# A change to a kernel

A Trainium2 kernel in raw Bass. Each change is traced through the code before it is run; then its result is given, and at the end why.

## The inputs

From the reference program:

~~~python
D_MODEL = 1024
BATCH = 1
SEQ = 512
DEPTH = 1
DEC_BATCH = 8
DEC_SEQ = 1
PAST_LEN = 2048
PAGE_SIZE = 128
MIX_WIDTH = D_MODEL
HEAD_DIM = 64
ATTN_WIDTH = MIX_WIDTH // 2
N_Q_HEADS = ATTN_WIDTH // HEAD_DIM
N_KV_HEADS = 2
GQA_GROUP = N_Q_HEADS // N_KV_HEADS
KV_WIDTH = N_KV_HEADS * HEAD_DIM
WINDOW = 128
GM_WIDTH = MIX_WIDTH - ATTN_WIDTH
GM_GROUPS = 4
GM_DIM = GM_WIDTH // GM_GROUPS
CHUNK = 128
D_FF = 2816
PLE_DIM = 256
IN_COLS = ATTN_WIDTH + 2 * KV_WIDTH + 2 * GM_WIDTH
SPLITS = (ATTN_WIDTH, ATTN_WIDTH + KV_WIDTH, ATTN_WIDTH + 2 * KV_WIDTH,
          ATTN_WIDTH + 2 * KV_WIDTH + GM_WIDTH)
RMS_EPS = 1e-6
LN_EPS = 1e-5
ATTN_SCALE = HEAD_DIM ** -0.5
kernel_name = "hymba_swa_sink_gmlp_macaron_step"
_drawn_inputs = setup_inputs
def setup_inputs(seed: int = 0) -> dict:
    key = jax.random.key(seed)
    ks = iter(jax.random.split(key, 40))
    f32 = jnp.float32
    L, D, F = DEPTH, D_MODEL, D_FF
    def nrm(shape, scale):
        return jax.random.normal(next(ks), shape, f32) * scale
    def gain(shape):
        return 1.0 + nrm(shape, 0.05)
    return {
        "x_prompt": nrm((BATCH, SEQ, D), 1.0),
        "x_sample": nrm((DEC_BATCH, DEC_SEQ, D), 1.0),
        "cache_k_win": nrm((L, DEC_BATCH, WINDOW, N_KV_HEADS, HEAD_DIM), 1.0),
        "cache_v_win": nrm((L, DEC_BATCH, WINDOW, N_KV_HEADS, HEAD_DIM), 1.0),
        "p_prompt": nrm((L, BATCH, SEQ, PLE_DIM), 1.0),
        "p_sample": nrm((L, DEC_BATCH, DEC_SEQ, PLE_DIM), 1.0),
        "g_ffn1": gain((L, D)),
        "w1_ffn1": nrm((L, D, F), D ** -0.5),
        "w3_ffn1": nrm((L, D, F), D ** -0.5),
        "w2_ffn1": nrm((L, F, D), F ** -0.5),
        "g_mix": gain((L, D)),
        "w_in": nrm((L, D, IN_COLS), D ** -0.5),
        "b_in": nrm((L, IN_COLS), 0.02),
        "attn_sinks": nrm((L, N_Q_HEADS), 0.5),
        "gm_ln_g": gain((L, GM_WIDTH)),
        "gm_ln_b": nrm((L, GM_WIDTH), 0.02),
        "gm_w_s": nrm((L, GM_GROUPS, CHUNK, CHUNK), CHUNK ** -0.5),
        "gm_b_s": 1.0 + nrm((L, GM_GROUPS, CHUNK), 0.1),
        "w_out": nrm((L, MIX_WIDTH, D), MIX_WIDTH ** -0.5),
        "b_out": nrm((L, D), 0.02),
        "g_ffn2": gain((L, D)),
        "w1_ffn2": nrm((L, D, F), D ** -0.5),
        "w3_ffn2": nrm((L, D, F), D ** -0.5),
        "w2_ffn2": nrm((L, F, D), F ** -0.5),
        "g_ple": gain((L, D)),
        "w_ple_gate": nrm((L, D, D), D ** -0.5),
        "w_ple_proj": nrm((L, PLE_DIM, D), PLE_DIM ** -0.5),
        "g_final": gain((D,)),
    }
def setup_inputs(seed=0):
    import zlib
    import numpy as np
    out = dict(_drawn_inputs(seed))
    spreads = {}
    factors = {'attn_sinks': 8.0, 'gm_ln_b': 2.855, 'b_out': 3.337, 'g_ffn2': 3.458, 'g_ple': 169.957}
    for name, (base, spread) in spreads.items():
        noise = np.random.default_rng([zlib.crc32(name.encode()), seed]).standard_normal(out[name].shape)
        drawn = base * np.exp(spread * noise) if base else spread * noise
        out[name] = __import__('jax').numpy.asarray(drawn.astype(out[name].dtype))
    for name, factor in factors.items():
        out[name] = (out[name] * factor).astype(out[name].dtype)
    return out
~~~

## The kernel

This version passes the check below. Parts that the changes do not touch are left out, as marked.

~~~python
import collections
from contextlib import ExitStack
import concourse.bass as bass
from concourse import mybir
F32 = mybir.dt.float32
F32R = mybir.dt.float32r
I32 = mybir.dt.int32
ALU = mybir.AluOpType
ACT = mybir.ActivationFunctionType
AX_X = mybir.AxisListType.X
P = 128
D, FF, PLE = 1024, 2816, 256
TP, TS = 512, 8
T = TP + TS
HALF = T // 2
NB = TP // P
KD, KF, KP = D // P, FF // P, PLE // P
HD, NQ, NKV, GQ = 64, 8, 2, 4
GM, GG = 512, 4
# ... lines 20 to 29 left out
Y_BANKS = (1, 0, (4, 2), (7, 5), 3)
ROW_BANK = 6
TOKEN_BANK = (5, 3)
N_WHOLE = KD - 3
N_TOKEN = 2
CUT = N_TOKEN * P
ROW0, ROW = N_WHOLE * P, (KD - N_WHOLE) * P
# ... lines 37 to 41 left out
N_IN = 14
# ... lines 43 to 59 left out
H_SLOT = (2, 3, 0, 1, 2, 3, 0, 1, 2, 3, 0)
# ... lines 61 to 71 left out
N_STD = 8
# ... lines 73 to 80 left out
def ffn_steps():
    loads = ffn_loads()
    steps = []
# ... lines 84 to 100 left out
    def put(n, place, *what):
        at[(n, place)] = at.get((n, place), []) + list(what)
# ... lines 103 to 110 left out
    for n, (kind, p, i) in enumerate(UNITS):
# ... lines 112 to 124 left out
        kind, p, i = UNITS[n]
# ... lines 126 to 186 left out
def last_keys(s):
    if s == 0:
        return [("in", u) for u in range(N_IN)]
    return [("gate", 0), ("proj", 0), ("proj", 1)] + [("gate", m) for m in range(1, KD)]
def weight_plan(steps):
# ... lines 192 to 204 left out
        for key in (last_keys(0) + [("out", m) for m in range(KD)] if s == 0 else last_keys(1)):
# ... lines 206 to 209 left out
    def tile(key, s_, parts=1):
# ... lines 211 to 217 left out
    for s in range(2):
        half = 1
        for kind, *arg in ffn_loads():
# ... lines 221 to 233 left out
            elif kind == "last":
# ... lines 235 to 243 left out
                tile(last_keys(s)[0], (MIX_SLOTS, LAST_SLOTS)[s][0])
            else:
                for r, t in enumerate(arg[0]):
                    key = ("up", s, t)
# ... lines 248 to 250 left out
        if s == 0:
            keys = last_keys(0) + [("out", m) for m in range(KD)]
# ... lines 253 to 255 left out
        else:
            for n, key in enumerate(last_keys(1)[1:], 1):
                tile(key, LAST_SLOTS[n])
    return done, cell, slot, free, raw, index
def mixer_steps():
    extra = {
        (1, 3): [("stat_sum",)],
        (1, 4): [("cache_turn",)],
# ... lines 264 to 272 stand in the diff
        (9, 7): [("s_copy",)],
        (10, 2): [("s_turn",)],
        (10, 3): [("s_max",)],
# ... lines 276 to 278 left out
        (11, 4): [("s_pt",), ("norm_stats", 3), ("norm_sums",)],
# ... lines 280 to 282 left out
        (12, 4): [("spatial", 0), ("gm", 0)],
        (12, 6): [("gm_lo", 0)],
        (12, 7): [("spatial", 1)],
        (13, 0): [("gm", 1)],
        (13, 2): [("gm_lo", 1)],
        (13, 4): [("spatial", 2)],
        (13, 6): [("gm", 2)],
    }
    def put(u, k, *stages):
        extra[(u, k)] = list(stages) + extra.get((u, k), [])
    for u, name in enumerate(IN_ORDER[:-1]):
        if name[0] == "g":
# ... lines 295 to 301 stand in the diff
        put(u + 1, 1, ("p_scale", i))
        put(u + 1, 3, ("p_turn", i, 0))
        put(u + 1, 5, ("p_turn", i, 1))
        put(u + 1, 7, ("values", i))
        put(u + 2, 2, ("o_take", i))
    steps = []
    for u in range(14):
        for k in range(KD):
            steps += extra.pop((u, k), [])
            steps.append(("gemm", u, k))
# ... lines 312 to 318 stand in the diff
    steps = mixer_steps()
    ffn = ffn_steps()
    done, cell, slot, free, raw, index = weight_plan(ffn)
    with ExitStack() as ctx:
# ... lines 323 to 342 left out
        ones = sb("ones", [P, P])
# ... lines 344 to 354 left out
                w_raw = sb("w_raw", [P, 14, 512], scope=under)
            wl = sb("w_lo", [P, 14, 512], F32R, s)
# ... lines 357 to 377 left out
        with ExitStack() as s:
# ... lines 379 to 389 left out
            mix_hi = sb("mix_hi", [P, 8, T], F32R, s)
# ... lines 391 to 394 left out
            ws_t = sb("ws_t", [P, GG, P], scope=s)
            bs_all = sb("bs_all", [P, GG, P], scope=s)
# ... lines 397 to 402 left out
            with ExitStack() as early:
                ws_rows = sb("ws_rows", [P, GG, P], scope=early)
            sp = sb("sp", [P, T], scope=s)
            sps = (sp, diag)
            s_p = sb("s_p", [64, W + 1], scope=s)
# ... lines 408 to 413 stand in the diff
            st = sb("st", [P, 32], scope=s)
            bn = sb("bn", [P, NB + 1, GG, 6], scope=s)
            mv = sb("mv", [P, NB + 1, 2], scope=s)
            w00 = sb("w00", [TS, GG], scope=s)
            w00_diag = sb("w00_diag", [TS, GG, TS], scope=s)
# ... lines 419 to 425 left out
            s_sp = sb("s_sp", [P, GG, TS], scope=s)
# ... lines 427 to 442 left out
        ps = ctx.enter_context(nc.psum_tensor("ps", [P, 8, 512], F32))
        raw_in = [sem(f"raw_in{i}") for i in range(10)]
        w_hi_ready, w_lo_ready = sem("w_hi_ready"), sem("w_lo_ready")
# ... lines 446 to 454 left out
        x_ready = sem("x_ready")
# ... lines 456 to 470 left out
        w_negated, last_lo, out_lo = sem("w_negated"), sem("last_lo"), sem("out_lo")
        next_lo = sem("next_lo")
# ... lines 473 to 482 left out
        ws_turned, ws_taken, ws_ready = sem("ws_turned"), sem("ws_taken"), sem("ws_ready")
        g_turned, g_taken = sem("g_turned"), sem("g_taken")
        kv_turned, kv_taken = sem("kv_turned"), sem("kv_taken")
        ws_summed, bs_ready = sem("ws_summed"), sem("bs_ready")
# ... lines 487 to 495 left out
        gm_ready, gm_hi, gm_lo = sem("gm_ready"), sem("gm_hi"), sem("gm_lo")
# ... lines 497 to 509 left out
        xf_ready = sem("xf_ready")
        y_turned = sem("y_turned")
        y_ready, y_right_ready = [sem(f"y_ready{b}") for b in range(NB + 1)], sem("y_right_ready")
        out_done = sem("out_done")
# ... lines 514 to 538 left out
        def w_part(s, n, k_half, m):
            kind, p, i = UNITS[n]
            if kind == "up":
# ... lines 542 to 550 left out
        def slot_read(s, p):
            before = [q for q in range(p) if H_SLOT[q] == H_SLOT[p]]
            if not before:
                return done[("up", s, N_STD - 1)]
# ... lines 555 to 559 left out
        def flat(ap):
            return ap.rearrange("p a t -> p (a t)")
        def banks(first, step):
# ... lines 563 to 574 stand in the diff
                                                  and key not in next_first)}
        def lo_wait(eng, key):
            if key in by_pool:
# ... lines 578 to 580 left out
            elif key in first_out:
                eng.wait_ge(out_lo, first_out.index(key) + 1)
            elif key in next_first:
                eng.wait_ge(next_lo, next_first.index(key) + 1)
            elif key in first_up:
                eng.wait_ge(up_lo, first_up.index(key) + 1)
            elif key in late_gates:
                eng.wait_ge(gate_lo, late_gates.index(key) + 1)
            else:
                i = summed.index(key)
                eng.wait_ge(lo_in[i % 2], 16 * (i // 2 + 1))
        def std_source(key):
            if key[0] == "up":
# ... lines 594 to 605 left out
        def std_key(s, arg):
            kind, *rest = arg
            if kind == "next":
                return last_keys(s)[rest[0]]
            return (kind, s, *rest)
# ... lines 611 to 619 left out
        def _(sp_):
# ... lines 621 to 683 left out
            for r0, name in ((C_LNG, "gm_ln_g"), (C_LNB, "gm_ln_b")):
                sp_.dma_start(rows[r0:r0 + GG, :], a[name][0].rearrange("(k p) -> k p", p=P)).then_inc(rows_in, 16)
            load_ffn(0, 2)
            def store_windows():
                sp_.wait_ge(kv_taken, 4)
                sp_.dma_start(o["v_win_prompt"][0, 0].rearrange("w h d -> w (h d)"), v_rows[:, NB - 1, :]
                              ).then_inc(out_done, 16)
                sp_.dma_start(o["k_win_prompt"][0, 0].rearrange("w h d -> w (h d)"), k_rows[:, 0, :]
                              ).then_inc(out_done, 16)
                sp_.dma_start(o["v_win_sample"][0, :, W - 1].rearrange("b h d -> b (h d)"), v_rows[0:TS, NB, :]
                              ).then_inc(out_done, 16)
                sp_.dma_start(o["k_win_sample"][0, :, W - 1].rearrange("b h d -> b (h d)"), k_rows[0:TS, 1, :]
                              ).then_inc(out_done, 16)
            def load_mixer():
# ... lines 698 to 713 left out
                for dst, src in ((o["k_win_sample"], a["cache_k_win"]), (o["v_win_sample"], a["cache_v_win"])):
                    sp_.dma_start(dst[0, :, 0:W - 1].rearrange("b w h d -> b (w h d)"),
                                  src[0, :, 1:W].rearrange("b w h d -> b (w h d)")).then_inc(out_done, 16)
# ... lines 717 to 745 left out
            sp_.wait_ge(out_done, 16 * 8)
# ... lines 747 to 750 left out
            for key in last_keys(1)[1:]:
                if key == ("gate", 4):
# ... lines 753 to 762 stand in the diff
            sp_.wait_ge(y_ready[NB], 1)
            sp_.dma_start(o["y_sample"].rearrange("b t (k c) -> k (b t) c", k=KD), y_s[:]).then_inc(out_done, 16)
            sp_.wait_ge(out_done, 16 * 14)
        @block.scalar
        def _(act):
            def split_hi(key):
                act.wait_ge(raw_in[slot[key]], raw[key])
                nc.scalar.activation(w_at(wh, key), w_at(w_raw, key), ACT.Copy).then_inc(w_hi_ready, 1)
                if key in summed:
                    act.wait_ge(w_hi_ready, index[key] + 1)
                    nc.scalar.activation(w_at(wl, key), w_at(wh, key).bitcast(F32), ACT.Copy,
                                         scale=-1.0).then_inc(w_negated, 1)
            def x_hi(stat, m):
                act.wait_ge(x_ready, 8 * stat + m - 7)
                nc.scalar.activation(xg[stat][0][:, m, :], x[:, m, :], ACT.Copy,
                                     scale=col(8 * stat + m)).then_inc(xg_hi_ready, 1)
            def square(stat, m, bufs):
                act.wait_ge(x_ready, 8 * stat + m - 7)
                act.wait_ge(sq_added, max(9 * stat + m - 7 - len(bufs), 9 * stat - 8))
                nc.scalar.activation(bufs[m % len(bufs)][:], x[:, m, :], ACT.Square).then_inc(sq_made, 1)
            def spread(stat):
                act.wait_ge(stat_spread, stat + 1)
                nc.scalar.activation(rstd[:, 0:TP], ps[:, 6, :], ACT.Copy).then_inc(rstd_ready, 1)
                nc.scalar.activation(rstd[:, TP:T], ps[:, 7, 8:8 + TS], ACT.Copy).then_inc(rstd_ready, 1)
            def ffn_stage(s):
                for kind, *arg in ffn:
# ... lines 789 to 801 left out
                    elif kind == "xo_hi":
# ... lines 803 to 808 left out
                        nc.scalar.activation(xo_at(xo_hi, op), xo_at(xo_raw, op),
                                             ACT.Copy).then_inc(xo_hi_ready, 1)
                    elif kind == "w_hi_a":
# ... lines 812 to 814 left out
                        nc.scalar.activation(w_cells(wh, s, j, "a11"), w_cells(w_raw, s, j, "a11"),
                                             ACT.Copy).then_inc(unit_hi, 1)
                    elif kind == "w_hi_13":
                        j, = arg
                        act.wait_ge(w_summed, 4 * (N_UNIT * s + j) + 2)
                        nc.scalar.activation(w_cells(wh, s, j, "s1", 2), w_cells(w_raw, s, j, "s1", 2),
                                             ACT.Copy).then_inc(unit_hi, 1)
                    elif kind == "w_hi_24":
                        j, = arg
                        act.wait_ge(w_summed, 4 * (N_UNIT * s + j) + 4)
                        nc.scalar.activation(w_cells(wh, s, j, "s2", 2), w_cells(w_raw, s, j, "s2", 2),
                                             ACT.Copy).then_inc(unit_hi, 1)
# ... lines 827 to 837 left out
                    elif kind == "w_hi_22":
# ... lines 839 to 843 left out
                        nc.scalar.activation(w_cells(wh, s, j, "a22"), w_second(s, j, 1), ACT.Copy).then_inc(unit_hi, 1)
# ... lines 845 to 871 left out
                    elif kind == "h_hi":
# ... lines 873 to 876 left out
                        nc.scalar.activation(flat(hop_hi[:, H_SLOT[p], 0:n, :]), flat(hop[:, H_SLOT[p], 0:n, :]),
                                             ACT.Copy).then_inc(h_hi_ready, 1)
                    elif kind == "hs_hi":
# ... lines 880 to 882 left out
                        nc.scalar.activation(flat(hop_hi[:, H_SLOT[p], 3:7, :]), flat(hop[:, H_SLOT[p], 3:7, :]),
                                             ACT.Copy).then_inc(hs_hi_ready, 1)
                    elif kind == "x_hi":
                        x_hi(2 * s + 1, *arg)
                    elif kind == "sq":
                        m, = arg
                        stat = 2 * s + 1
                        act.wait_ge(x_ready, 8 * stat + m - 7)
# ... lines 891 to 899 left out
                    elif kind == "p_split" and s:
                        act.wait_ge(p_ready, KP)
                        nc.scalar.activation(p_hi[:], p_t[:], ACT.Copy).then_inc(pple_hi, 1)
# ... lines 903 to 935 left out
            split_hi(("up", 0, 2))
# ... lines 937 to 940 left out
            for kind, *arg in steps:
                if kind == "gemm" and arg[1] == (2 if arg[0] < 6 else 5) and 2 < arg[0] < 13:
                    split_hi(mix_keys[arg[0] + 2])
                elif kind == "gemm" and arg == [12, 7]:
                    split_hi(("out", 1))
                elif kind == "gemm" and arg == [13, 5]:
# ... lines 947 to 949 left out
                elif kind == "cache_turn":
                    act.wait_ge(cache_turned, 1)
                    nc.scalar.activation(cache_k_t[:], ps[:, 4:6, :].rearrange("p a (b w) -> p (a b) w", w=W),
                                         ACT.Copy).then_inc(cache_taken, 1)
                elif kind == "ws_turn":
# ... lines 955 to 960 stand in the diff
                    c = {"q": C_Q, "k": C_K, "v": C_V, "u": C_U, "g": C_G}[name[0]] + j
                    act.wait_ge(z_scaled, u + 1)
                    if name[0] in "ug":
# ... lines 964 to 972 left out
                elif kind == "gelu_mid":
                    act.wait_ge(gelu_arg, n_gelu)
                    nc.scalar.activation(tb, tb, ACT.Tanh, scale=GELU_C).then_inc(gelu_tanh, 1)
                elif kind == "g_turn":
                    g, bank = arg[0], 4
                    act.wait_ge(g_turned, g + 1)
                    nc.scalar.activation(g_rows[:, 0:NB, g * P:(g + 1) * P],
                                         ps[:, bank, :].rearrange("p (b c) -> p b c", c=P), ACT.Copy)
                    nc.scalar.activation(g_rows[0:TS, NB, g * P:(g + 1) * P], ps[0:TS, bank + 1, 0:P],
                                         ACT.Copy).then_inc(g_taken, 1)
                elif kind == "scores" and arg[0] == 0:
                    nc.scalar.activation(s_st[:, 6:7], ones[0:64, 0:1], ACT.Exp)
                elif kind == "kv_turn":
                    act.wait_ge(kv_turned, 1)
                    nc.scalar.activation(v_rows[:, 0:NB, :], ps[:, 6, :].rearrange("p (b c) -> p b c", c=P),
                                         ACT.Copy).then_inc(kv_taken, 1)
                    nc.scalar.activation(v_rows[0:TS, NB, :], ps[0:TS, 7, 0:P], ACT.Copy).then_inc(kv_taken, 1)
                    nc.scalar.activation(k_rows[:, 0, :], ps[:, 7, P:2 * P], ACT.Copy).then_inc(kv_taken, 1)
                    nc.scalar.activation(k_rows[0:TS, 1, :], ps[0:TS, 7, 2 * P:3 * P], ACT.Copy).then_inc(kv_taken, 1)
# ... lines 992 to 1000 left out
                elif kind == "p_turn":
# ... lines 1002 to 1004 left out
                    nc.scalar.activation(probs_t[:, b, :, 0:kn, :],
                                         ps[:, 6, :].rearrange("p (c k q) -> p c k q", c=NKV, k=2)[:, :, 0:kn, :],
                                         ACT.Copy).then_inc(probs_taken, 1)
                elif kind == "o_take":
# ... lines 1009 to 1011 left out
                    nc.scalar.activation(mix_hi[:, i // 2, part], ps[:, 7, part], ACT.Copy).then_inc(o_hi, 1)
                elif kind == "spatial" and arg[0] >= 2:
                    b = arg[0] - 2
                    act.wait_ge(g_normed, b + 1)
                    if b == 0:
                        act.dma_start(o["gm_v_prompt"][0, 0], gv_rows[:, b, :]).then_inc(out_done, 16)
                    else:
                        act.dma_start(o["gm_v_sample"][0].rearrange("b t c -> (b t) c"), gv_rows[0:TS, b, :]
                                      ).then_inc(out_done, 16)
                elif kind == "gm":
                    g = arg[0]
                    act.wait_ge(gm_ready, g + 1)
                    nc.scalar.activation(mix_hi[:, 4 + g, :], sps[g % 2][:], ACT.Copy, scale=0.5).then_inc(gm_hi, 1)
# ... lines 1025 to 1029 left out
                elif kind == "s_take":
                    act.wait_ge(s_out, 1)
                    for c in range(NKV):
                        part = slice(c * HD, (c + 1) * HD)
                        nc.scalar.activation(mix_hi[part, 0:4, TP:T],
                                             s_o[part, :, c * GQ:(c + 1) * GQ].rearrange("p s j -> p j s"),
                                             ACT.Copy).then_inc(s_hi, 1)
# ... lines 1037 to 1042 left out
            act.wait_ge(out_done, 16 * 8)
# ... lines 1044 to 1046 left out
            for m in range(N_WHOLE):
# ... lines 1048 to 1054 left out
                act.wait_ge(x_ready, 24 + m + 1)
                nc.scalar.activation(sq[:], x[:, m, :], ACT.Square).then_inc(sq_made, 1)
            t = slice(CUT, T)
            for m in range(N_WHOLE, KD):
# ... lines 1059 to 1062 left out
                act.wait_ge(x_ready, 24 + m + 1)
                nc.scalar.activation(sq[:, t], x[:, m, t], ACT.Square).then_inc(sq_made, 1)
            def token_gate(b):
                act.wait_ge(last_made, KD - N_WHOLE + b + 1)
# ... lines 1067 to 1070 left out
            act.wait_ge(x_ready, 24 + KD + 1)
            nc.scalar.activation(ta[:, 0:ROW], x_t[:, 0, :], ACT.Square, accum_out=token_sums[:, 0:1]).then_inc(sq_made, 1)
            token_gate(1)
            def y_rows(b):
                nc.scalar.activation(y[:, b, 0:512], ps[:, Y_BANKS[b], :], ACT.Copy, scale=rs[:, b:b + 1]
                                     ).then_inc(y_ready[b], 1)
            act.wait_ge(rs_ready, 1)
            act.wait_ge(y_turned, 1)
            y_rows(0)
            for b in range(N_TOKEN, NB):
                for h in range(2):
                    act.wait_ge(y_turned, 2 * b + h - 1)
                    nc.scalar.activation(y[:, b, h * 512:(h + 1) * 512], ps[:, Y_BANKS[b][h], :],
                                         ACT.Copy, scale=rs[:, b:b + 1]).then_inc(y_ready[b], 1)
            act.wait_ge(y_turned, 7)
            nc.scalar.activation(y_s[:], ps[0:KD * TS, Y_BANKS[NB], 0:P], ACT.Copy, scale=rs[0:KD * TS, NB:NB + 1]
                                 ).then_inc(y_ready[NB], 1)
# ... lines 1088 to 1095 stand in the diff
            def split_lo(key):
                if key in first_out or key in first_up:
                    return
                if key in summed:
                    i = summed.index(key)
                    src = std_source(key)
                    pool.wait_ge(w_negated, i + 1)
                    if i > 1:
# ... lines 1104 to 1108 left out
                nc.gpsimd.tensor_tensor(w_at(wl, key), w_at(w_raw, key), w_at(wh, key).bitcast(F32),
                                        ALU.subtract).then_inc(w_lo_ready, 1)
# ... lines 1111 to 1119 left out
            def ffn_stage(s):
                for kind, *arg in ffn:
                    if kind == "w" or kind == "hi" and std_key(s, arg) in summed and of_stage(s, arg):
# ... lines 1123 to 1140 left out
            nc.gpsimd.memset(ones[:], 1.0).then_inc(consts_ready, 1)
# ... lines 1142 to 1158 left out
            for kind, *arg in steps:
# ... lines 1160 to 1169 left out
                elif kind == "ws_turn":
                    pool.wait_ge(ws_taken, 1)
                    nc.gpsimd.affine_select(out=ws_t[:], in_=ws_t[:], compare_op=ALU.is_ge, fill=0.0, base=0,
                                            pattern=[[0, GG], [1, P]], channel_multiplier=-1).then_inc(ws_ready, 1)
# ... lines 1174 to 1189 left out
        def _(dve):
# ... lines 1191 to 1221 left out
            def x_lo(stat, m):
                dve.wait_ge(xg_hi_ready, 8 * stat + m + 1)
                nc.vector.scalar_tensor_tensor(out=xg[stat][1][:, m, :], in0=x[:, m, :], scalar=col(8 * stat + m),
                                               in1=xg[stat][0][:, m, :].bitcast(F32),
                                               op0=ALU.mult, op1=ALU.subtract).then_inc(xg_lo_ready, 1)
# ... lines 1227 to 1235 left out
            def ffn_stage(s):
                if s:
                    dve.wait_ge(out_done, 16 * 8)
                for kind, *arg in ffn:
                    if kind == "lo" and arg[0] == "last":
                        key = std_key(s, arg)
# ... lines 1242 to 1248 stand in the diff
                                                ALU.subtract).then_inc(next_lo, 1)
                    elif kind == "swi_a":
                        f, = arg
# ... lines 1252 to 1256 left out
                        dve.wait_ge(unit_done, done[("up", s, 2 * f)])
                        nc.vector.tensor_tensor(halves(ta), pair(STD_PAIR[2 * f]), halves(rstd[:]),
                                                ALU.mult).then_inc(a_ready, 1)
                    elif kind == "swi_b":
# ... lines 1261 to 1264 left out
                        dve.wait_ge(unit_done, done[("up", s, 2 * f + 1)])
# ... lines 1266 to 1304 left out
                    elif kind == "xo_lo":
# ... lines 1306 to 1308 left out
                        nc.vector.tensor_tensor(xo_at(xo_lo, op), xo_at(xo_raw, op), xo_at(xo_hi, op).bitcast(F32),
                                                ALU.subtract).then_inc(xo_lo_ready, 1)
                    elif kind == "w_sum13":
# ... lines 1312 to 1320 left out
                        nc.vector.tensor_tensor(w_cells(w_raw, s, j, "s3"), w_second(s, j, 0),
                                                w_cells(w_raw, s, j, "a11"), ALU.subtract).then_inc(w_summed, 1)
                    elif kind == "w_sum24":
# ... lines 1324 to 1326 left out
                        nc.vector.tensor_tensor(w_cells(w_raw, s, j, "s2"),
                                                w_cells(w_raw, s, j, "s1"),
                                                w_cells(w_raw, s, j, "a11"), ALU.subtract).then_inc(w_summed, 1)
# ... lines 1330 to 1502 left out
            for kind, *arg in steps:
# ... lines 1504 to 1572 left out
                elif kind == "o_take":
# ... lines 1574 to 1576 left out
                    nc.vector.tensor_tensor(mix_lo[:, i // 2, part], ps[:, 7, part],
                                            mix_hi[:, i // 2, part].bitcast(F32), ALU.subtract).then_inc(o_lo, 1)
                elif kind == "norm_stats":
# ... lines 1580 to 1584 left out
                elif kind == "norm_sums":
                    dve.wait_ge(stats_made, GG * (NB + 1))
# ... lines 1587 to 1595 left out
                elif kind == "norm":
                    b = arg[0]
                    n = P if b < NB else TS
# ... lines 1599 to 1604 stand in the diff
                        nc.vector.scalar_tensor_tensor(out=bs_all[:, g, :], in0=ps[:, 4, g * P:(g + 1) * P],
                                                       scalar=col(C_LNB + g), in1=bs_all[:, g, :], op0=ALU.mult,
                                                       op1=ALU.add).then_inc(bs_ready, 1)
                elif kind == "spatial":
                    g = arg[0]
                    dve.wait_ge(spatial_made, g + 1)
                    if g > 1:
                        dve.wait_ge(gm_lo, g - 1)
                    elif g:
                        dve.wait_ge(stat_spread, 2)
                    dve.wait_ge(bs_ready, GG)
                    if g == 0:
                        link(nc.vector.tensor_copy(s_sp[:].rearrange("p g s -> p (g s)"), ps[:, 5, 384:384 + GG * TS]))
# ... lines 1618 to 1624 left out
                elif kind == "gm":
                    g = arg[0]
                    dve.wait_ge(spatial_taken, g + 1)
                    dve.wait_ge(gelu_done, GG + g + 1)
                    nc.vector.tensor_tensor(sps[g % 2][:], sps[g % 2][:], gu[:, g % 2, :], ALU.mult).then_inc(gm_ready, 1)
                elif kind == "gm_lo":
                    g = arg[0]
                    dve.wait_ge(gm_hi, g + 1)
                    nc.vector.scalar_tensor_tensor(out=mix_lo[:, 4 + g, :], in0=sps[g % 2][:], scalar=0.5,
                                                   in1=mix_hi[:, 4 + g, :].bitcast(F32), op0=ALU.mult,
                                                   op1=ALU.subtract).then_inc(gm_lo, 1)
# ... lines 1636 to 1677 left out
                elif kind == "s_lo":
                    for c in range(NKV):
                        part = slice(c * HD, (c + 1) * HD)
                        dve.wait_ge(s_hi, c + 1)
                        nc.vector.tensor_tensor(mix_lo[part, 0:4, TP:T],
                                                s_o[part, :, c * GQ:(c + 1) * GQ].rearrange("p s j -> p j s"),
                                                mix_hi[part, 0:4, TP:T].bitcast(F32), ALU.subtract).then_inc(s_lo, 1)
            for m in range(KD):
                dve.wait_ge(unit_done, done[("out", m)])
                nc.vector.scalar_tensor_tensor(out=halves(x[:, m, :]), in0=pair((m + 1) % 3), scalar=col(C_BOUT + m),
                                               in1=halves(x[:, m, :]), op0=ALU.add,
                                               op1=ALU.add).then_inc(x_ready, 1)
# ... lines 1690 to 1712 left out
            for m in range(N_WHOLE):
# ... lines 1714 to 1719 left out
                if 1 <= m <= 4:
                    key = late_gates[m - 1]
                    dve.wait_ge(w_hi_ready, index[key] + 1)
                    nc.vector.tensor_tensor(w_at(wl, key), w_at(w_raw, key), w_at(wh, key).bitcast(F32),
                                            ALU.subtract).then_inc(gate_lo, 1)
# ... lines 1725 to 1728 left out
                nc.vector.scalar_tensor_tensor(out=x[:, m, :], in0=tq, scalar=0.5, in1=x[:, m, :], op0=ALU.mult,
                                               op1=ALU.add).then_inc(x_ready, 1)
                dve.wait_ge(x_ready, 24 + m + 1)
                nc.vector.tensor_scalar(xf[:, m, :], x[:, m, :], col(C_FIN + m), None, ALU.mult).then_inc(xf_ready, 1)
            t = slice(CUT, T)
            for i, m in enumerate(range(N_WHOLE, KD)):
# ... lines 1735 to 1741 left out
                nc.vector.scalar_tensor_tensor(out=x[:, m, t], in0=tq[:, t], scalar=0.5, in1=x[:, m, t], op0=ALU.mult,
                                               op1=ALU.add).then_inc(x_ready, 1)
                dve.wait_ge(x_ready, 24 + m + 1)
                nc.vector.tensor_scalar(xf[:, m, t], x[:, m, t], col(C_FIN + m), None, ALU.mult).then_inc(xf_ready, 1)
            dve.wait_ge(xf_ready, KD)
            nc.vector.tensor_copy(sample_xf.rearrange("p (k t) -> p k t", k=KD), xf[:, :, TP:T]
                                  ).then_inc(samples_packed, 1)
            dve.wait_ge(sq_added, 28 + N_WHOLE + 2)
# ... lines 1750 to 1759 left out
            def token_add(b):
                nc.vector.scalar_tensor_tensor(out=x_t[:, b, :], in0=tq[:, 0:ROW], scalar=0.5, in1=ps[:, ROW_BANK, 0:ROW],
                                               op0=ALU.mult, op1=ALU.add).then_inc(x_ready, 1)
                dve.wait_ge(x_ready, 24 + KD + b + 1)
            def token_mean(b):
                link(nc.vector.scalar_tensor_tensor(out=var[:, b:b + 1], in0=token_sums[:, b:b + 1], scalar=1.0 / D,
                                                    in1=row_mean[:, b:b + 1], op0=ALU.mult, op1=ALU.add))
            def token_rows(b):
                nc.vector.scalar_tensor_tensor(out=y[:, b, ROW0:D], in0=x_t[:, b, :], scalar=rs[:, b:b + 1], in1=g_row[:],
# ... lines 1769 to 1775 stand in the diff
            c = slice(0, NB + 1)
            n = KD * TS
            nc.vector.tensor_scalar(row_mean, ps[:, LAST_STAT_BANK, 0:N_TOKEN], 1.0 / D, RMS_EPS, ALU.mult, ALU.add)
            nc.vector.tensor_scalar(var[0:n, NB:NB + 1], ps[0:n, LAST_STAT_BANK, NB:NB + 1], 1.0 / D, RMS_EPS,
                                    ALU.mult, ALU.add)
            link(nc.vector.tensor_scalar(var[:, N_TOKEN:NB], ps[:, LAST_STAT_BANK, N_TOKEN:NB], 1.0 / D, RMS_EPS,
# ... lines 1782 to 1792 left out
                if i < 2:
                    link(step)
            step.then_inc(rs_ready, 1)
# ... lines 1796 to 1804 stand in the diff
            token_mean(1)
            b = slice(1, 2)
            nc.vector.tensor_scalar(var[:, 7:8], var[:, b], -0.5, None, ALU.mult)
# ... lines 1808 to 1819 left out
            dve.wait_ge(y_turned, 8)
            middle_rows(1)
        @block.tensor
        def _(pe):
# ... lines 1824 to 1854 left out
            def product(s, n, r):
# ... lines 1856 to 1867 left out
                if r == 1:
# ... lines 1869 to 1872 left out
                    elif n == N_UNIT - 1:
                        pe.wait_ge(x_ready, 16 * s + 5)
# ... lines 1875 to 1894 left out
                for k in range(kn):
                    if kind == "up":
                        hi = xo_hi[:, op, k, :]
                        lo = xo_t4_lo[:, k, :] if op == T4 else xo_lo[:, op, k, :]
                    else:
                        p = DN_CHUNKS[c][k]
                        hi, lo = hop_hi[:, H_SLOT[p], op, :], hop_lo[:, H_SLOT[p], op, :]
# ... lines 1902 to 2078 left out
            for kind, *arg in steps:
                if kind == "gemm":
                    u, k = arg
                    key = ("in", u)
                    if k == 0:
                        if u < 2:
                            pe.wait_ge(x_ready, 7 + u)
# ... lines 2086 to 2099 left out
                elif kind == "out":
                    m, k = arg
                    key = ("out", m)
                    if k == 0:
# ... lines 2104 to 2107 left out
                        elif m == 1:
                            pe.wait_ge(spatial_taken, GG)
                        else:
                            pe.wait_ge(z_scaled, 14)
                    if m == 0 and k >= 4:
                        pe.wait_ge(gm_lo, k - 3)
# ... lines 2114 to 2127 left out
                elif kind == "ws_turn":
                    pe.wait_ge(ws_in, 16)
                    pe.wait_ge(rstd_ready, 4)
                    for g in range(GG):
                        ins = turn(ps[:, 6, g * P:(g + 1) * P], ws_rows[:, g, :])
                    ins.then_inc(ws_turned, 1)
                elif kind == "g_turn":
                    g = arg[0]
                    bank = 4
                    pe.wait_ge(gelu_done, g + 1)
                    pe.wait_ge(masked, sum(1 for u in ITEM_UNIT if u <= IN_ORDER.index(f"g{g}") + 1))
                    for b in range(NB):
# ... lines 2140 to 2149 stand in the diff
                    for b in range(NB):
                        turn(ps[:, 6, b * P:(b + 1) * P], v_t[:, b * P:(b + 1) * P])
                    pe.transpose(ps[0:TS, 7, 0:P], v_t[:, TP:T], ident[:])
                    turn(ps[:, 7, P:2 * P], k_t[:, TP - P:TP])
                    pe.transpose(ps[0:TS, 7, 2 * P:3 * P], k_t[:, TP:T], ident[:]).then_inc(kv_turned, 1)
                elif kind == "scores":
# ... lines 2156 to 2165 left out
                    if i == 5:
                        pe.wait_ge(bs_ready, GG)
# ... lines 2168 to 2204 left out
                elif kind == "spatial":
                    g = arg[0]
                    pe.wait_ge(g_centred, NB + 1)
                    pe.wait_ge(ws_ready, 1)
# ... lines 2209 to 2247 left out
            for m in range(2, KD):
                key = ("out", m)
                if m > 2:
                    lo_wait(pe, key)
                    pe.wait_ge(x_ready, 8 + m - 2)
# ... lines 2253 to 2256 left out
            pe.wait_ge(x_ready, 16 + 7)
            unit(("gate", 0), xg[3], 0, ready=(xg_lo_ready, 24))
            pe.wait_ge(pple_lo, 1)
            for i in range(2):
                key = ("proj", i)
                lo_wait(pe, key)
                for q in range(4):
# ... lines 2264 to 2266 left out
                    elif m == 0:
                        pe.wait_ge(x_ready, 16 + 8)
# ... lines 2269 to 2311 left out
            def sum_of(src, b, first, last):
                return pe.matmul(ps[:, LAST_STAT_BANK, b:b + 1], src[:, b * P:(b + 1) * P], ones[:, 0:1],
                                 start=first, stop=last, skip_group_check=True)
            def turn_rows(b):
                for m in range(N_WHOLE, KD):
                    ins = turn(ps[:, ROW_BANK, (m - N_WHOLE) * P:(m - N_WHOLE + 1) * P], x[:, m, b * P:(b + 1) * P])
                return ins
            def turn_back(b, bank, ks):
                for i, k in enumerate(ks):
                    ins = turn(ps[:, bank, i * P:(i + 1) * P], xf[:, k, b * P:(b + 1) * P])
                return ins
            def turn_middle(b):
                return turn(ps[:, ROW_BANK, ROW:512], xf[:, N_WHOLE - 1, b * P:(b + 1) * P])
# ... lines 2325 to 2330 stand in the diff
            pe.wait_ge(sq_made, 24 + KD)
            for b in range(N_TOKEN, NB):
                sum_of(ssq, b, True, False)
                sum_of(sq, b, False, True)
            pe.wait_ge(samples_packed, 2)
            pe.matmul(ps[0:KD * TS, LAST_STAT_BANK, NB:NB + 1], sample_sq, ones[:, 0:1],
                      start=True, stop=True, skip_group_check=True).then_inc(stat_summed, 1)
# ... lines 2338 to 2346 stand in the diff
            for b in range(N_TOKEN, NB):
                for h in range(2):
                    turn_back(b, Y_BANKS[b][h], range(4 * h, 4 * h + 4)).then_inc(y_turned, 1)
            pe.wait_ge(gate_ready, KD + 2)
# ... lines 2351 to 2357 stand in the diff
        "g_ffn2", "w1_ffn2", "w3_ffn2", "w2_ffn2", "g_ple", "w_ple_gate", "w_ple_proj", "g_final"]
_OUTS = [("y_prompt", (1, TP, D)), ("y_sample", (TS, 1, D)), ("k_win_prompt", (1, 1, W, NKV, HD)),
         ("v_win_prompt", (1, 1, W, NKV, HD)), ("k_win_sample", (1, TS, W, NKV, HD)),
# ... lines 2361 to 2378 left out
~~~

## The check

Each version is built for the chip and then run in the instruction-level simulator with its race detector on. The run must end, and the outputs must be finite and agree with the reference within bounds. A version can fail by a data race, a semaphore race, a deadlock, NaN or inf, wrong values, a read of memory that it has not written, or a refusal by the build. The simulator fills memory that was never written with NaN and refuses most reads of bytes that still belong to an earlier tile.

## Change 1, to the kernel above

~~~diff
--- before.py
+++ after.py
@@ -264,9 +264,9 @@
         (2, 1): [("stat_spread",), ("evac", 0), ("evac", 1)],
         (3, 1): [("ws_turn",)],
         (3, 5): [("kv_turn",)],
-        (7, 7): [("ws_sum",)],
+        (7, 7): [("ws_lo",), ("ws_sum",)],
         (5, 4): [("norm_stats", 0)],
-        (7, 4): [("norm_stats", 1)],
+        (7, 4): [("ws_hi",), ("norm_stats", 1)],
         (9, 4): [("norm_stats", 2)],
         (9, 3): [("s_build",)],
         (9, 5): [("s_scores",)],
@@ -295,7 +295,7 @@
             put(u + 2, 0, ("g_turn", int(name[1])))
         if name[0] in "ug":
             put(u + 1, 6, ("gelu_end", u))
-            put(u + 1, 3, ("gelu_mid", u))
+            put(u + 1, 2 if u == 12 else 3, ("gelu_mid", u))
     for i, u in enumerate(ITEM_UNIT):
         put(u, 3, ("scores", i))
         put(u, 6, ("soft", i))
@@ -312,7 +312,7 @@
         if u > 1:
             steps.append(("evac", u))
     assert not extra, extra
-    steps += [("gm_lo", 2), ("spatial", 3), ("out", 0, 0), ("out", 0, 1), ("gelu_mid", 13)]
+    steps += [("gm_lo", 2), ("out_lo",), ("spatial", 3), ("out", 0, 0), ("out", 0, 1), ("gelu_mid", 13)]
     steps += [("out", 0, k) for k in range(2, 7)] + [("out", 1, k) for k in range(7)] + [("out", 2, 0)]
     return steps + [("gelu_end", 13), ("gm", 3), ("gm_lo", 3), ("out", 0, 7), ("out", 1, 7)]
 def hybrid_decoder_layer(nc, a, o):
@@ -408,6 +408,7 @@
             s_new = sb("s_new", [64, 64], scope=s)
             s_pt = sb("s_pt", [P, 64], scope=s)
             mix_lo = sb("mix_lo", [P, 8, T], F32R, s)
+            ws_t_hi, ws_t_lo, ws_ones = mix_hi[:, 4, 0:GG * P], mix_lo[:, 4, 0:GG * P], mix_lo[:, 5, 0:P]
             v_rows = sb("v_rows", [P, NB + 1, P], scope=s)
             k_rows = sb("k_rows", [P, 2, P], scope=s)
             sink = sb("sink", [P, NQ], scope=s)
@@ -563,12 +564,12 @@
             return ps[:, first:first + step + 1:step, 0:HALF]
         last_index = {key: i for i, key in enumerate(key for key in index if key[0] == "last")}
         summed = [("up", 0, n) for n in range(4, N_STD)] + last_keys(0)[:1]
-        summed += [("up", 1, n) for n in range(3, N_STD)] + last_keys(1)[:2] + last_keys(1)[3:6]
+        summed += [("up", 1, n) for n in range(3, N_STD - 2)] + last_keys(1)[:1] + last_keys(1)[3:6]
         first_out = [("in", u) for u in range(3, 8)] + [("in", u) for u in range(8, N_IN)] + [("out", m) for m in range(3)]
-        low_steps = [("gemm", 1, 6), ("gemm", 1, 7), ("gemm", 3, 7), ("gemm", 4, 7), ("gemm", 5, 7)] + [("gemm", u - 2, 7) for u in range(8, N_IN)] + [("gemm", 12, 7), ("gemm", 13, 2), ("out", 0, 4)]
+        low_steps = [("gemm", 1, 6), ("gemm", 1, 7), ("gemm", 3, 7), ("gemm", 4, 7), ("gemm", 5, 7)] + [("gemm", u - 2, 7) for u in range(8, N_IN)] + [("gemm", 12, 7), ("out_lo",), ("out", 0, 4)]
         late_gates = [("gate", m) for m in range(4, KD)]
         first_up = [("up", 0, n) for n in range(4)]
-        next_first = last_keys(0)[1:3] + last_keys(1)[2:3]
+        next_first = last_keys(0)[1:3] + [("up", 1, n) for n in range(N_STD - 2, N_STD)] + last_keys(1)[1:3]
         by_pool = {key: i for i, key in enumerate(key for key in index if key[0] != "last"
                                                   and key not in summed and key not in first_out
                                                   and key not in late_gates and key not in first_up
@@ -753,10 +754,10 @@
                     sp_.wait_ge(unit_done, done[("gate", 0)])
                     sp_.dma_start(g_row[:], a["g_final"][ROW0:D].partition_broadcast(P)).then_inc(g_in, 16)
                 load(key, std_source(key))
-            sp_.wait_ge(y_right_ready, 1)
-            sp_.dma_start(o["y_prompt"][0, 0:P, ROW0:D], y[:, 0, ROW0:D]).then_inc(out_done, 16)
-            sp_.wait_ge(y_ready[0], 2)
-            sp_.dma_start(o["y_prompt"][0, 0:P, 0:ROW0], y[:, 0, 0:ROW0]).then_inc(out_done, 16)
+            sp_.wait_ge(y_right_ready, 2)
+            sp_.dma_start(o["y_prompt"][0, 0:P, 512:D], y[:, 0, 512:D]).then_inc(out_done, 16)
+            sp_.wait_ge(y_ready[0], 1)
+            sp_.dma_start(o["y_prompt"][0, 0:P, 0:512], y[:, 0, 0:512]).then_inc(out_done, 16)
             for b in range(N_TOKEN, NB):
                 sp_.wait_ge(y_ready[b], 2)
                 sp_.dma_start(o["y_prompt"][0, b * P:(b + 1) * P, :], y[:, b, :]).then_inc(out_done, 16)
@@ -955,6 +956,10 @@
                     act.wait_ge(ws_turned, 1)
                     nc.scalar.activation(ws_t[:], ps[:, 6, :].rearrange("p (g s) -> p g s", g=GG),
                                          ACT.Copy).then_inc(ws_taken, 1)
+                elif kind == "ws_hi":
+                    act.wait_ge(ws_ready, 1)
+                    nc.scalar.activation(ws_ones, ones[:], ACT.Copy)
+                    nc.scalar.activation(ws_t_hi, ws_t[:].rearrange("p g t -> p (g t)"), ACT.Copy).then_inc(ws_ready, 1)
                 elif kind == "evac":
                     u, name = arg[0], IN_ORDER[arg[0]]
                     j = int(name[1:] or 0)
@@ -1088,8 +1093,8 @@
             act.wait_ge(y_turned, 8)
             act.wait_ge(rs_ready, 2)
             y_rows(1)
-            act.wait_ge(y_right_ready, 2)
-            act.wait_ge(y_ready[1], 2)
+            act.wait_ge(y_right_ready, 4)
+            act.wait_ge(y_ready[1], 1)
             act.dma_start(o["y_prompt"][0, P:2 * P, :], y[:, 1, :]).then_inc(out_done, 16)
         @block.gpsimd
         def _(pool):
@@ -1242,7 +1247,7 @@
                         dve.wait_ge(w_hi_ready, index[key] + 1)
                         nc.vector.tensor_tensor(w_at(wl, key), w_at(w_raw, key), w_at(wh, key).bitcast(F32),
                                                 ALU.subtract).then_inc(last_lo, 1)
-                    elif kind == "lo" and std_key(s, arg) in next_first:
+                    elif kind in ("lo", "w") and std_key(s, arg) in next_first:
                         key = std_key(s, arg)
                         dve.wait_ge(w_hi_ready, index[key] + 1)
                         nc.vector.tensor_tensor(w_at(wl, key), w_at(w_raw, key), w_at(wh, key).bitcast(F32),
@@ -1599,6 +1604,10 @@
                     v = g_rows[0:n, b, :]
                     nc.vector.tensor_scalar(v, v, mv[0:n, b, 0:1], rs[0:n, b:b + 1], ALU.subtract,
                                             ALU.mult).then_inc(g_centred, 1)
+                elif kind == "ws_lo":
+                    dve.wait_ge(ws_ready, 2)
+                    nc.vector.tensor_tensor(ws_t_lo, ws_t[:].rearrange("p g t -> p (g t)"), ws_t_hi.bitcast(F32),
+                                            ALU.subtract).then_inc(ws_ready, 1)
                 elif kind == "ws_sum":
                     dve.wait_ge(ws_summed, 1)
                     for g in range(GG):
@@ -1769,7 +1778,7 @@
                                                op0=ALU.mult, op1=ALU.mult).then_inc(y_right_ready, 1)
             def middle_rows(b):
                 nc.vector.tensor_scalar(y[:, b, 512:ROW0], ps[:, ROW_BANK, ROW:512], rs[:, b:b + 1], None, ALU.mult
-                                        ).then_inc(y_ready[b], 1)
+                                        ).then_inc(y_right_ready, 1)
             token_gated(0)
             dve.wait_ge(stat_summed, 4)
             token_add(0)
@@ -1796,9 +1805,9 @@
             dve.wait_ge(rs_ready, 1)
             dve.wait_ge(g_in, 16)
             token_rows(0)
+            middle_rows(0)
             token_gated(1)
             dve.wait_ge(y_turned, 2)
-            middle_rows(0)
             token_add(1)
             link(nc.vector.tensor_tensor_reduce(out=ta[:, 0:ROW], in0=x_t[:, 1, :], in1=x_t[:, 1, :], scale=1.0, scalar=0.0,
                                                 op0=ALU.mult, op1=ALU.add, accum_out=token_sums[:, 1:2]))
@@ -2140,10 +2149,10 @@
                         turn(ps[:, bank, b * P:(b + 1) * P], g_t[:, b * P:(b + 1) * P])
                     pe.transpose(ps[0:TS, bank + 1, 0:P], g_t[:, TP:T], ident[:]).then_inc(g_turned, 1)
                 elif kind == "ws_sum":
-                    pe.wait_ge(ws_ready, 1)
+                    pe.wait_ge(ws_ready, 3)
                     pe.wait_ge(masked, sum(1 for u in ITEM_UNIT if u <= 7))
-                    pe.matmul(ps[:, 4, :], ones[:], ws_t[:].rearrange("p g t -> p (g t)"), start=True,
-                              stop=True).then_inc(ws_summed, 1)
+                    pe.matmul(ps[:, 4, :], ws_ones, ws_t_hi, start=True, stop=False)
+                    pe.matmul(ps[:, 4, :], ws_ones, ws_t_lo, start=False, stop=True).then_inc(ws_summed, 1)
                 elif kind == "kv_turn":
                     pe.wait_ge(z_done, 2)
                     pe.wait_ge(ws_taken, 1)
@@ -2325,6 +2334,8 @@
             token_unit(0)
             pe.wait_ge(rstd_ready, 8)
             turn_rows(0)
+            pe.wait_ge(xf_ready, N_WHOLE)
+            turn_middle(0)
             pe.wait_ge(sq_added, 28 + N_WHOLE + 2)
             for b in range(N_TOKEN):
                 sum_of(ssq, b, True, True)
@@ -2338,9 +2349,8 @@
             token_unit(1)
             pe.wait_ge(xf_ready, KD)
             pe.wait_ge(z_ready, KD)
-            turn_back(0, Y_BANKS[0], range(N_WHOLE - 1))
-            pe.wait_ge(x_ready, 24 + KD + 1)
-            turn_middle(0).then_inc(y_turned, 1)
+            turn_back(0, Y_BANKS[0], range(N_WHOLE - 1)).then_inc(y_turned, 1)
+            pe.wait_ge(y_right_ready, 2)
             turn_rows(1).then_inc(y_turned, 1)
             pe.wait_ge(rs_ready, 1)
             pe.wait_ge(gate_ready, KD + 1)
@@ -2351,7 +2361,6 @@
             pe.transpose(ps[0:KD * TS, Y_BANKS[NB], 0:P], sample_xf, ident[:]).then_inc(y_turned, 1)
             turn_back(1, Y_BANKS[1], range(N_WHOLE - 1))
             pe.wait_ge(x_ready, 24 + KD + 2)
-            pe.wait_ge(y_ready[0], 2)
             turn_middle(1).then_inc(y_turned, 1)
 _INS = ["x_prompt", "x_sample", "cache_k_win", "cache_v_win", "p_prompt", "p_sample", "g_ffn1", "w1_ffn1", "w3_ffn1",
         "w2_ffn1", "g_mix", "w_in", "b_in", "attn_sinks", "gm_ln_g", "gm_ln_b", "gm_w_s", "gm_b_s", "w_out", "b_out",
~~~

### Trace

1. The hunks in order.
- Schedule: `ws_hi` enters at (7,4), `ws_lo` at (7,7) before `ws_sum`.
- `gelu_mid` of unit 12 moves from (13,3) to (13,2).
- A step `("out_lo",)` appears after `gm_lo` 2.
- Views `ws_t_hi`, `ws_t_lo`, `ws_ones` lie over `mix_hi` row 4 and `mix_lo` rows 4 and 5.
- `summed` loses ("up",1,6), ("up",1,7) and ("proj",0). `next_first` gains them. `low_steps` swaps one entry.
- SP output waits and column ranges of `y` block 0 change.
- ACT gains `ws_hi`; its last waits become `y_right_ready` 4 and `y_ready[1]` 1.
- DVE takes "w" as well as "lo" for `next_first`, gains `ws_lo`, counts `middle_rows` on `y_right_ready`, and runs `middle_rows(0)` earlier.
- PE `ws_sum` becomes two F32R products in bank 4. `turn_middle(0)` moves up, with changed waits around it.

2. Does the `ws` chain order itself? Pool's `affine_select` raises `ws_ready` to 1. ACT waits for 1, writes `ws_ones` then `ws_t_hi`, and raises it to 2. DVE waits for 2, writes `ws_t_lo`, and raises it to 3. PE waits for 3. Each increment follows the previous one, so no wait can be met by another engine's increment. ACT is strict FIFO, so the increment on the second Copy covers the first. `ones` was set by Pool before its `affine_select`.

3. Shapes and bytes: `GG * P` is 512, within T = 520. The ones view is [128,128], the moving view [128,512], and the output one bank of 512 fp32. `start=True` then `start=False, stop=True` accumulate hi and lo. The low part is ws_t minus its rounded copy, so the sum stays close to fp32.

4. Who next writes these views? ACT `gm` 0 writes `mix_hi` row 4 at (12,4), after `gm_ready`, which follows `spatial_taken` and `spatial_made` on PE. PE products finish in order, so the `ws_sum` reads are over. DVE writes `mix_lo` rows 4 and 5 in `gm_lo` 0 and 1, behind the same chain. Rows 0 to 3 belong to the attention items. No printed line reads rows 4 and 5 earlier.

5. Can `ws_lo` or `ws_sum` wait in a circle? At (7,7) DVE runs `ws_lo` first. It needs ACT's (7,4), which needs Pool's work from (3,1). PE needs only these before `ws_sum`, so no cycle appears.

6. `gelu_mid` of unit 12: `put` puts it ahead of `("gm_lo", 1)` at (13,2). ACT waits for `gelu_arg`, then applies tanh to `tb`. DVE's `gm_lo` 1 needs ACT `gm` 1 from (13,0), already issued. The producer of `gelu_arg` is left out, but evac 12 precedes unit 13.

7. Counts of `low_steps`: 5 + 6 + 3 = 14. `first_out` holds 5 + 6 + 3 = 14. Index 12 is ("out",1), now at `out_lo`. ACT split its high part at gemm [12,7], and PE wants it at ("out",1,0), later than `out_lo`. The order is consistent.

8. Tail, block 0. `ROW0` = 640 and `ROW` = 384. `token_rows(0)` writes y columns 640:1024 and `middle_rows(0)` 512:640, giving `y_right_ready` 2. ACT `y_rows(0)` writes 0:512, giving `y_ready[0]` 1. SP's two DMAs wait for exactly these. Block 1 reaches 4 and 1, as ACT waits. The `out_done` total is unchanged.

9. Is `turn_middle(0)` finished before `middle_rows(0)` reads bank 6? PE issues it after `xf_ready` 5, before the final sums. DVE passes `dve.wait_ge(stat_summed, 4)` and `rs_ready` 1 first. The sample product's `stat_summed` increment and the sums behind it come later in PE order. The three earlier increments are left out, but the row turn already relied on that same position. `turn_rows(1)` rewrites bank 6 after `y_right_ready` 2, which comes after both `token_add(0)` and `middle_rows(0)`. `turn_middle(1)` loses `y_ready[0]`, but that earlier wait covers block 0 and `x_ready` 24+KD+2 covers `token_add(1)`.

10. `y_turned` runs 1 (back 0), 2 (rows 1), 3 to 6, 7 (sample), 8 (middle 1). ACT's waits 1, 3 to 6, 7, 8 and DVE's 2 and 8 agree. PE's stop at `y_right_ready` 2 needs no later PE work: DVE's wait for `y_turned` 2 now stands after `middle_rows(0)`.

11. Now the reclassified weights. `summed` has 4+1+3+1+3 entries and is used by position throughout. `next_first` is in1, in2, up(1,6), up(1,7), proj0, proj1, so `next_lo` should reach 6. DVE reaches the ups before the "next" keys of stage 1, which matches.

12. Which engine made the low part of ("up",1,6) before? It was in `summed`: ACT wrote the negated copy and Pool issued the accumulating DMA. Pool enters by `if kind == "w" or kind == "hi" and std_key(s, arg) in summed and of_stage(s, arg)`. The "w" arm is unconditional; only the "hi" arm tests `summed`. DVE's new `kind in ("lo", "w")` shows that the up keys arrive as "w".

13. Does Pool drop the key now? Its `split_lo` begins `if key in first_out or key in first_up: return`. ("up",1,6) is in neither. It is no longer in `summed`, so that arm is skipped. The next printed action is `nc.gpsimd.tensor_tensor(w_at(wl, key), w_at(w_raw, key), w_at(wh, key).bitcast(F32), ALU.subtract).then_inc(w_lo_ready, 1)`. Previously no "w" key was in `next_first`: that list held only last keys, reached through "lo". So the passing code had no need of a test, and the diff adds none on Pool. The body after Pool's condition and five lines in `split_lo` are left out; a filter there cannot be seen.

14. What follows: for ("up",1,6), Pool subtracts into `wl`, and DVE subtracts into the same cells after `dve.wait_ge(w_hi_ready, index[key] + 1)`. Nothing printed orders Pool against DVE. PE's `lo_wait` takes the `next_first` arm and waits only for `next_lo`, so Pool's write is also unordered with PE's read. The values are equal, so the numbers would survive, but two writers and a reader with no order are a data race. ("up",1,7) repeats it.

15. Weighing: the `ws` views, the output counts and the bank 6 reuse close. The double low split of the two stage 1 up units is met first and holds on every schedule if the hidden Pool lines carry no filter. The forecast is a data race on `wl` between Pool and DVE, with the hidden lines the main doubt.

Verdict before the run: it fails with a data race (chance of passing: 36 in 100).

### Result

The version failed with a data race.

~~~text
RaceCondition: Single-core race (core 0)
READ(w_raw) without proper synchronization with prior op WRITE(w_lo) which is DVE instruction #786, but this READ is only synchronized with DVE instructions through #777.
Prior Instruction I-5162 : DVE TensorTensor wait:S[w_hi_ready]>=39 out=[dt.float32r@w_lo_set+4096:[[7168, 128], [1, 1024]]] in=[dt.float32@w_raw_set+4096:[[7168, 128], [1, 1024]], dt.float32@w_hi_set+4096:[[7168, 128], [1, 1024]]] op=AluOpType.subtract  update:S[next_lo]++1
Current Instruction I-3293 :  PL TensorTensor wait:S[w_hi_ready]>=39 out=[dt.float32r@w_lo_set+4096:[[7168, 128], [1, 1024]]] in=[dt.float32@w_raw_set+4096:[[7168, 128], [1, 1024]], dt.float32@w_hi_set+4096:[[7168, 128], [1, 1024]]] op=AluOpType.subtract  update:S[w_lo_ready]++1
~~~

## Trying a fix

Steps 13 and 14 found it. Both I-5162 on DVE and Pool's I-3293 follow `w_hi_ready` 39, but Pool is ordered only through DVE #777, not #786. Their READ(w_raw) against WRITE(w_lo) likely means shared bytes, contrary to step 14's harmless values. Pool's `split_lo` must skip `next_first`.

~~~diff
--- before.py
+++ after.py
@@ -1100,5 +1100,5 @@
         def _(pool):
             def split_lo(key):
-                if key in first_out or key in first_up:
+                if key in first_out or key in first_up or key in next_first:
                     return
                 if key in summed:
~~~

Pool now returns for both stage 1 up keys, leaving DVE as the only writer of their low part, and `lo_wait` already watches `next_lo`. `by_pool` already leaves `next_first` out, so the `w_lo_ready` counts should match again. What remains is a left-out wait around Pool's call or in the loader that expects Pool's old work, or a second fault in the tail or the `ws` views hidden by this one. A pass is more likely than not. Chance of passing: 85 in 100.

The patched version passed the check.

The pass confirms that Pool's second subtraction was the fault. The guard cures it by removing the duplicate, adds no wait, and keeps DVE's new work and the rest of the change. No other printed place needs it. That both names share bytes was put as likely. The try also rested on left-out lines around Pool's call and in the loader, where a wait for Pool's old work could have stood; the pass settles that none blocked the run. The patched version was not run on a chip.

## Why change 1 failed

The message reports that Pool's read of the raw weight is not ordered after DVE's write of the low part. Order alone would not be enough: the two share bytes, so a subtraction that runs after the other one reads the low part in place of the raw weight. The rule is that, where the low part shares bytes with the raw weight, only one engine may do the subtraction for a key. While the two keys were in `summed`, `split_lo` took that branch for them and DVE made no low part of theirs, so the unconditional "w" arm was harmless.

A chip would be harmed: its engines run in parallel and only semaphores order them, and whichever engine is second may subtract hi from a value already reduced.

The trace in hindsight. The forecast was right. Steps 12 to 14 decided it: the unconditional "w" arm and the early return that lacks `next_first`.

Step 14 is false in "The values are equal, so the numbers would survive": the message sets a read of w_raw against a write of w_lo at the same offset, so the two share bytes, and a second subtraction can start from lo and give lo minus hi. Step 5 is false in "PE needs only these before `ws_sum`": PE also waits there for `masked`, a wait that the change leaves as it was.

Steps 12 and 13 rested partly on left-out Pool lines; the result settles that no filter stood there. Step 6 rested on the unprinted producer of `gelu_arg`, step 9 on the left-out earlier `stat_summed` increments; the patched version passes with both unchanged.

To carry over. When a change moves keys from one engine's list to another's, follow each moved key through the old engine's dispatch and early returns to see that it now does nothing, and check whether the output shares bytes with the input before calling duplicated work harmless.
